# A change to a kernel

A Trainium2 kernel in raw Bass. Each change is traced through the code before it is run; then its result is given, and at the end why.

## The inputs

From the reference program:

~~~python
D_MODEL = 1024
BATCH = 1
SEQ = 1024
DEPTH = 1
PLE_DIM = 256
D_POOL = D_MODEL // 2
POOL_WINDOWS = (2, 4, 8, 16)
N_POOL_GROUPS = len(POOL_WINDOWS)
POOL_GROUP_DIM = D_POOL // N_POOL_GROUPS
SB_HEADS = 8
SB_HEAD_DIM = 64
D_SB = SB_HEADS * SB_HEAD_DIM
Q_BLOCK = 128
D_FF = ((8 * D_MODEL // 3 + 255) // 256) * 256
D_IN = D_POOL + 3 * D_SB + 2 * D_MODEL
RMS_EPS = 1e-6
ML_H = 4
ML_HD = D_MODEL // 8
ML_W = ML_H * ML_HD
ML_CONV = 4
ML_CHUNK = 64
ATT_H = 8
ATT_KV = 2
ATT_HD = 64
ATT_W = ATT_H * ATT_HD
WINDOW = 128
ATT_BLOCK = WINDOW
ROPE_THETA = 10000.0
MIX_W = ML_W + ATT_W
IN_COLS = 4 * ML_W + 2 * ML_H + ATT_W + 2 * ATT_KV * ATT_HD
D_FF_2 = 2816
FFN_CONV = 3
N_MOD = 6
_drawn_inputs = setup_inputs
def setup_inputs(seed=0):
    out = dict(first_inputs(seed))
    for name, value in second_inputs(seed + 1).items():
        if name != "x":
            out[name + "_2"] = value
    return out
def setup_inputs(seed=0):
    import zlib
    import numpy as np
    out = dict(_drawn_inputs(seed))
    spreads = {}
    factors = {'norm_mix': 4.479,
     'pool_scale': 6.354,
     'norm_ffn': 4.471,
     'norm_ple': 200.0,
     'norm_final': 2.759,
     'pre_mix_g_2': 3.991,
     'ml_conv_b_2': 64.0,
     'ml_i_b_2': 200.0,
     'ml_norm_g_2': 24.983,
     'attn_sinks_2': 51.912,
     'attn_norm_g_2': 15.416,
     'post_mix_g_2': 10.343,
     'pre_ffn_g_2': 2.919,
     'ffn_conv_b_2': 7.697,
     'post_ffn_g_2': 11.192}
    for name, (base, spread) in spreads.items():
        noise = np.random.default_rng([zlib.crc32(name.encode()), seed]).standard_normal(out[name].shape)
        drawn = base * np.exp(spread * noise) if base else spread * noise
        out[name] = __import__('jax').numpy.asarray(drawn.astype(out[name].dtype))
    for name, factor in factors.items():
        out[name] = (out[name] * factor).astype(out[name].dtype)
    return out
~~~

## The kernel

This version passes the check below. Parts that the changes do not touch are left out, as marked.

~~~python
from contextlib import ExitStack
import numpy as np
import concourse.bass as bass
from concourse import mybir
F32 = mybir.dt.float32
F32R = mybir.dt.float32r
BF16 = mybir.dt.bfloat16
ACT = mybir.ActivationFunctionType
ALU = mybir.AluOpType
AX = mybir.AxisListType
P = 128
T = 1024
D = 1024
KD = D // P
NB = T // P
HALF = 512
NH = T // HALF
# ... lines 18 to 22 left out
SB_DIM = 64
D_FF = 2816
KF = D_FF // P
PLE = 256
ML_H, ML_D = 4, 128
ML_CONV = 4
AT_H, AT_KV, AT_DIM = 8, 2, 64
FFN_CONV = 3
FFN_GROUP = 2
EXACT_FROM = 16.0
VEC = {}
def _columns():
    at = 0
# ... lines 36 to 51 left out
def constants():
# ... lines 53 to 61 left out
    k2 = np.arange(2 * P)[None, :]
    put("band_neg", np.where((k2 > p) & (k2 <= p + P), 0.0, NEG).astype(np.float32))
    put("later_neg", np.where(p > j, NEG, 0.0).astype(np.float32))
    half = AT_DIM // 2
# ... lines 66 to 78 left out
class Queue:
    def __init__(self, sem):
        self.sem, self.count, self.steps, self.passed = sem, 0, [], {}
    def wait(self, *tokens):
        for t in tokens:
            if t is None:
                continue
            if isinstance(t, list):
                self.wait(*t)
            elif self.passed.get(id(t[0]), 0) < t[1]:
                self.passed[id(t[0])] = t[1]
                self.steps.append(("wait", t[0], t[1]))
    def do(self, step, *tokens):
        self.wait(*tokens)
        self.steps.append(("do", step, None))
    def mark(self, step, *tokens):
        self.wait(*tokens)
        self.count += 1
        self.steps.append(("do", step, (self.sem, 1)))
        return (self.sem, self.count)
    def now(self):
        return (self.sem, self.count) if self.count else None
    def play(self, engine):
        for kind, a, b in self.steps:
            if kind == "wait":
                engine.wait_ge(a, b)
            else:
                made = a(engine)
                if b is not None:
                    made.then_inc(b[0], b[1])
class Buf:
    def __init__(self, ap, busy=None):
        self.ap, self.ready, self.busy = ap, [], list(busy or [])
    def written(self, *tokens):
        self.ready, self.busy = list(tokens), []
    def used(self, *tokens):
        self.busy += tokens
class Ring:
    def __init__(self, bufs):
        self.bufs, self.at = bufs, 0
    def take(self):
        b = self.bufs[self.at % len(self.bufs)]
        self.at += 1
        return b
def two_blocks(nc, io, stages=99):
    with ExitStack() as ctx:
        def sb_in(scope, name, shape, dt=F32):
            return scope.enter_context(nc.sbuf_tensor(name, shape, dt))
# ... lines 127 to 131 left out
        act = Queue(sem("s_scalar"))
        dve = Queue(sem("s_vector"))
        pe = Queue(sem("s_tensor"))
        pool = Queue(sem("s_gpsimd"))
        class Dma:
            def __init__(self, name):
                self.sem, self.count = sem(name), 0
            def start(self, queue, out, in_, *tokens):
                queue.wait(*tokens)
# ... lines 141 to 155 left out
        tmp_mem = sb("tmp_mem", [P, 2, T])
        norm_row = Buf(sb("norm_row", [P, T])[:, :])
        h_hi = sb("h_hi", [P, KD, T], F32R)
        h_lo = sb("h_lo", [P, KD, T], F32R)
        psum_mem = ctx.enter_context(nc.psum_tensor("psum_mem", [P, 8, HALF], F32))
        tmps = Ring([Buf(tmp_mem[:, i, :]) for i in range(2)])
        banks = [Buf(psum_mem[:, b, :]) for b in range(8)]
        class Pair:
            def __init__(self, i):
                self.i = i
                self.ap = psum_mem[:, 2 * i:2 * i + 2, :].rearrange("p a b -> p (a b)")
            @property
            def busy(self):
                return banks[2 * self.i].busy + banks[2 * self.i + 1].busy
            def half(self, n):
                return psum_mem[:, 2 * self.i + n, :]
            def written(self, *tokens):
                for b in (2 * self.i, 2 * self.i + 1):
                    banks[b].written(*tokens)
            @property
            def ready(self):
                return banks[2 * self.i].ready
            def used(self, *tokens):
                for b in (2 * self.i, 2 * self.i + 1):
                    banks[b].used(*tokens)
        pairs = Ring([Pair(i) for i in range(4)])
        def const(name, n=P, rows=P):
            return consts[0:rows, CONST[name]:CONST[name] + n]
# ... lines 184 to 187 left out
        def a_act(out, in_, func, *w, bias=0.0, scale=1.0):
            return act.mark(lambda e: e.activation(out, in_, func, bias=bias, scale=scale), *w)
        def a_copy(out, in_, *w):
            return act.mark(lambda e: e.copy(out, in_), *w)
        def v_copy(out, in_, *w):
            return dve.mark(lambda e: e.tensor_copy(out, in_), *w)
        def v_tt(out, a, b, op, *w):
            return dve.mark(lambda e: e.tensor_tensor(out, a, b, op), *w)
        def v_ts(out, a, s1, op0, *w, s2=None, op1=None):
            if op1 is None:
                return dve.mark(lambda e: e.tensor_scalar(out, a, s1, None, op0), *w)
            return dve.mark(lambda e: e.tensor_scalar(out, a, s1, s2, op0, op1), *w)
        def v_stt(out, a, s, b, op0, op1, *w):
            return dve.mark(lambda e: e.scalar_tensor_tensor(out=out, in0=a, scalar=s, in1=b, op0=op0, op1=op1), *w)
        def g_tt(out, a, b, op, *w):
            return pool.mark(lambda e: e.tensor_tensor(out, a, b, op), *w)
        def mm(out, lhsT, rhs, start, stop, *w):
            pe.do(lambda e: e.matmul(out, lhsT, rhs, start=start, stop=stop, skip_group_check=True), *w)
        def mm_mark(out, lhsT, rhs, start, stop, *w):
            return pe.mark(lambda e: e.matmul(out, lhsT, rhs, start=start, stop=stop, skip_group_check=True), *w)
        def transpose(out, in_, *w, rows=P):
            ident = consts[0:rows, CONST["ident"]:CONST["ident"] + rows]
            return pe.mark(lambda e: e.transpose(out, in_, ident), *w)
        def split(hi, lo, src, *w, bias=None):
            if bias is None:
                t_hi = a_copy(hi, src, *w)
                t_lo = v_tt(lo, src, hi.bitcast(F32), ALU.subtract, t_hi)
            else:
                t_hi = a_act(hi, src, ACT.Identity, *w, bias=bias)
                t_lo = v_stt(lo, src, bias, hi.bitcast(F32), ALU.add, ALU.subtract, t_hi)
            return [t_hi, t_lo]
# ... lines 219 to 263 left out
        class Weights:
            def __init__(self):
                self.raw = [Buf(w_raw[:, i, :]) for i in range(2)]
                self.dma = [Dma(f"w_load{i}") for i in range(2)]
                self.hi = [Buf(w_hi[:, i, :]) for i in range(2)]
                self.lo = [Buf(w_lo[:, i, :]) for i in range(2)]
                self.loaded = self.cut = self.taken = 0
            def load(self):
# ... lines 272 to 276 left out
                t = load(self.dma[i], self.raw[i].ap[:, 0:width], units[n][1], self.raw[i].busy)
                self.raw[i].written(t)
            def split(self):
                n, i = self.cut, self.cut % 2
                if n >= len(units):
                    return
                self.load()
                self.cut += 1
                width = units[n][1].shape[-1]
                raw, hi, lo = self.raw[i], self.hi[i], self.lo[i]
                t_hi = a_copy(hi.ap[:, 0:width], raw.ap[:, 0:width], raw.ready, hi.busy)
                t_lo = g_tt(lo.ap[:, 0:width], raw.ap[:, 0:width], hi.ap[:, 0:width].bitcast(F32), ALU.subtract,
                            t_hi, raw.ready, lo.busy)
                raw.used(t_hi, t_lo)
                hi.written(t_hi)
                lo.written(t_lo)
            def take(self, name):
                n, i = self.taken, self.taken % 2
                assert units[n][0] == name, (units[n][0], name)
                self.taken += 1
                while self.cut < self.taken:
                    self.split()
                return self.hi[i], self.lo[i]
            def ahead(self):
                while self.cut < min(self.taken + 1, len(units)):
                    self.split()
        weights = Weights()
        def project_steps(out, unit, blocks, rhs, waits):
            hi, lo = unit
            mark = None
            n = len(blocks)
            for k, b in enumerate(blocks):
                w_h, w_l = hi.ap[:, b * P:(b + 1) * P], lo.ap[:, b * P:(b + 1) * P]
                x_h, x_l, ready = rhs[k]
                for part, (w, x) in enumerate(((w_h, x_h), (w_h, x_l), (w_l, x_h))):
                    for half in range(NH):
                        cols = slice(half * HALF, (half + 1) * HALF)
                        last = k == n - 1 and part == 2
                        args = (out.half(half), w, x[:, cols], k == 0 and part == 0, last,
                                waits, ready, lo.ready if part == 2 else hi.ready)
                        if last and half == NH - 1:
                            mark = mm_mark(*args)
                        else:
                            mm(*args)
                yield
            hi.used(mark)
            lo.used(mark)
            out.written(mark)
        def one(name, rhs, blocks=tuple(range(KD)), unit=None):
            out = pairs.take()
            if unit is None:
                unit = weights.take(name)
                weights.ahead()
            for _ in project_steps(out, unit, blocks, rhs, out.busy):
                pass
            return out, out.ready[0]
        def two(names, rhs):
            outs, steps = [], []
            for name in names:
                out = pairs.take()
                outs.append(out)
                steps.append(project_steps(out, weights.take(name), tuple(range(KD)), rhs, out.busy))
            for _ in range(KD):
                for st in steps:
                    next(st)
            for st in steps:
                for _ in st:
                    pass
            weights.ahead()
            return [(out, out.ready[0]) for out in outs]
# ... lines 347 to 352 left out
        t_ib = v_copy(ident_bf[:, :], const("ident"), t_const)
        t_cb = v_copy(causal_bf[:, :], const("causal_neg"), t_const)
        t_bb = v_copy(band_bf[:, :], const("band_neg", 2 * P), t_const)
        for q in (pe, act, dve, pool):
            q.wait(t_const, t_vec)
        pe.wait(t_ib, t_cb, t_bb)
        h_busy = [[] for _ in range(KD)]
        h_ready = [[] for _ in range(KD)]
        def h_rhs(ks=range(KD)):
            return [(h_hi[:, k, :], h_lo[:, k, :], h_ready[k]) for k in ks]
        def h_used(mark):
            for k in range(KD):
                h_busy[k].append(mark)
        class SquareSum:
# ... lines 367 to 369 left out
            def add(self, ap, ready, scale=1.0):
                row = self.row
                self.n += 1
                if self.n == 1 and not self.out:
                    self.total = t_sq = a_act(row.ap, ap, ACT.Square, ready, row.busy, scale=scale)
                    return t_sq
                t = tmps.take()
                t_sq = a_act(t.ap, ap, ACT.Square, ready, t.busy, scale=scale)
# ... lines 378 to 382 left out
                else:
                    add = v_tt if self.n >= KD - 1 else g_tt
# ... lines 385 to 387 left out
            def sum_partitions(self, out, ap, start, stop, *w):
                return [mm_mark(out.half(half), const("ones"), ap[:, half * HALF:(half + 1) * HALF], start, stop,
                                out.busy if start else None, *w) for half in range(NH)]
            def inverse(self, eps=EPS, total=None):
                row, total, out, square = self.row, total or self.total, self.out, tmps.take()
# ... lines 393 to 396 left out
                out.written(*total)
                eps_ap = eps_col[:, 0:1] if eps == EPS else eps_col[:, 1:2]
                marks, made = [], []
                for half in range(NH):
                    cols = slice(half * HALF, (half + 1) * HALF)
                    r, v, sq = row.ap[:, cols], out.half(half), square.ap[:, cols]
                    t = a_act(r, v, ACT.Ln, total[half], row.busy,
                              bias=eps_ap, scale=1.0 / D)
                    t_r = a_act(r, r, ACT.Exp, t, scale=-0.5)
                    t = a_act(sq, r, ACT.Square, t_r, square.busy, scale=(0.5 / D) ** 0.5)
                    t = v_stt(sq, v, D * eps, sq, ALU.add, ALU.mult, t)
                    marks.append(t)
                    made.append(dve.mark((lambda r, sq: lambda e: e.scalar_tensor_tensor(
                        out=r, in0=sq, scalar=1.5, in1=r, op0=ALU.subtract, op1=ALU.mult, reverse0=True))(r, sq), t))
                out.used(*marks)
                square.written(*marks)
                square.used(*made)
                row.written(*made)
        eps_col = sb("eps_col", [P, 2])
        t_eps = [dve.mark(lambda e: e.memset(eps_col[:, 0:1], EPS)),
                 dve.mark(lambda e: e.memset(eps_col[:, 1:2], EPS * EPS))]
        act.wait(t_eps)
        def scaled_to_h(k, c, g):
            t_hi = a_act(h_hi[:, k, :], c.ap, ACT.Copy, c.ready, h_busy[k], scale=g)
            t_lo = v_stt(h_lo[:, k, :], c.ap, g, h_hi[:, k, :].bitcast(F32), ALU.mult, ALU.subtract, t_hi,
                         h_busy[k])
            c.used(t_hi, t_lo)
            h_ready[k], h_busy[k] = [t_hi, t_lo], []
        def unscale(out, ps, *w, factor=1.0, rows=slice(0, P)):
            if factor == 1.0:
                t = v_tt(out, ps.ap[rows, :], norm_row.ap[rows, :], ALU.mult, norm_row.ready, *w)
            else:
                t = v_stt(out, ps.ap[rows, :], factor, norm_row.ap[rows, :], ALU.mult, ALU.mult, norm_row.ready, *w)
            norm_row.used(t)
            return t
        def normed_to_h(chunks, row, gains, shifts):
            for k, c in enumerate(chunks):
                t = tmps.take()
                t_h = v_stt(t.ap, c.ap, gains(k), row.ap, ALU.mult, ALU.mult, c.ready, row.ready, t.busy)
                c.used(t_h)
                t.written(t_h)
                made = split(h_hi[:, k, :], h_lo[:, k, :], t.ap, t_h, h_busy[k], bias=shifts(k))
                t.used(*made)
                h_ready[k], h_busy[k] = made, []
        def load_x(scope, name, source, busy):
            mem = sb_in(scope, name, [P, KD, T])
            chunks = []
            for k in range(KD):
                c = Buf(mem[:, k, :])
                c.written(load(dma_x[k], c.ap, source[k], busy))
                chunks.append(c)
            return chunks
        def finish(chunks):
            for k, c in enumerate(chunks):
                t = out_dma.start(sync, io["out"][k], c.ap, c.ready)
            sync.wait(t)
        weights.split()
        weights.split()
        scope = ExitStack()
        x = load_x(scope, "x_first", io["x"], None)
        total = SquareSum(norm_row)
        for k, c in enumerate(x):
            scaled_to_h(k, c, vec("norm_mix", k))
            c.used(total.add(c.ap, c.ready))
        first_qk = two(("w_qkv", "w_qkv"), h_rhs())
        total.inverse()
        scope.close()
        outer = ExitStack()
        yb_hi = sb_in(outer, "yb_hi", [P, 4, T], F32R)
        yb_lo = sb_in(outer, "yb_lo", [P, 4, T], F32R)
        attn = ExitStack()
        free = fence()
# ... lines 469 to 629 stand in the diff
                sums(tiles[i - 2])
# ... lines 631 to 637 stand in the diff
        ya_hi = sb_in(outer, "ya_hi", [P, 4, T], F32R)
        ya_lo = sb_in(outer, "ya_lo", [P, 4, T], F32R)
        pool_scope = ExitStack()
        PAD = 16
        u_mem = [sb_in(pool_scope, f"u_mem{i}", [P, PAD + T]) for i in range(3)]
        pl_hi = [Buf(sb_in(pool_scope, f"pl_hi{i}", [P, T], F32R)[:, :]) for i in range(2)]
        pl_lo = [Buf(sb_in(pool_scope, f"pl_lo{i}", [P, T], F32R)[:, :]) for i in range(2)]
        t_zero = [dve.mark((lambda o: lambda e: e.memset(o, 0.0))(u[:, 0:PAD])) for u in u_mem]
        u_busy = []
        ya_ready = []
        def map_group(g):
            hi, lo = pl_hi[g % 2], pl_lo[g % 2]
            ps, mark = one("w_pool", [(hi.ap, lo.ap, [hi.ready, lo.ready])], (0,))
            hi.used(mark)
            lo.used(mark)
            s = tmps.take()
            t = v_ts(s.ap, ps.ap, vec("pool_scale", g), ALU.mult, mark, s.busy)
            ps.used(t)
            s.written(t)
            made = split(ya_hi[:, g, :], ya_lo[:, g, :], s.ap, t)
            s.used(*made)
            ya_ready.append(made)
        for g, window in enumerate(WINDOWS):
            ps, mark = one("w_u", h_rhs())
            h_used(mark)
            u, a, b = u_mem
            t = unscale(u[:, PAD:], ps, mark, u_busy)
            ps.used(t)
            src, width = u, 1
            dst = a
            t = v_tt(dst[:, PAD:], src[:, PAD:], src[:, PAD - 1:PAD - 1 + T], ALU.add, t, t_zero)
            width = 2
            while width < window:
                src, dst = dst, (b if dst is a else a)
                t = v_tt(dst[:, PAD:], src[:, PAD:], src[:, PAD - width:PAD - width + T], ALU.add, t)
                width *= 2
            s = tmps.take()
            t1 = v_ts(s.ap, dst[:, PAD:], 1.0 / window, ALU.mult, t, s.busy)
            t1 = v_tt(s.ap[:, 0:window], dst[:, PAD:PAD + window],
                      consts[:, CONST["inv_count"] + 16 * g:CONST["inv_count"] + 16 * g + window], ALU.mult, t1)
            t1 = v_tt(s.ap, s.ap, u[:, PAD:], ALU.subtract, t1)
            s.written(t1)
            hi, lo = pl_hi[g % 2], pl_lo[g % 2]
            made = split(hi.ap, lo.ap, s.ap, t1, hi.busy, lo.busy)
            s.used(*made)
            hi.written(made[0])
            lo.written(made[1])
            u_busy = made
            if g > 0:
                map_group(g - 1)
        merged_ready = []
        def merged_to_h(k):
            t_hi = a_copy(h_hi[:, k, :], merged[:, k, :], merged_ready[k], h_busy[k])
            sub = g_tt if k % 3 == 2 else v_tt
            t_lo = sub(h_lo[:, k, :], merged[:, k, :], h_hi[:, k, :].bitcast(F32), ALU.subtract, t_hi, h_busy[k],
                       merged_ready[k])
            h_ready[k], h_busy[k] = [t_hi, t_lo], []
        rhs_b = [(yb_hi[:, k, :], yb_lo[:, k, :], yb_split[k]) for k in range(4)]
        for m in range(KD):
            products = [one("w_ga", h_rhs()), one("w_gb", h_rhs())]
            h_used(products[1][1])
            if m == 0:
                map_group(3)
                pool_scope.close()
                free = fence()
                dve.wait(free)
                merged = sb_in(outer, "merged", [P, KD, T])
            gates = []
            for ps, mark in products:
                g = tmps.take()
                t = unscale(g.ap, ps, mark, g.busy)
                ps.used(t)
                t = a_act(g.ap, g.ap, ACT.Sigmoid, t)
# ... lines 711 to 717 left out
            ps, mark = one("w_ba", rhs_a, tuple(range(4)))
# ... lines 719 to 721 left out
            ps, mark = one("w_bb", rhs_b, tuple(range(4)))
            t2 = v_tt(g_b.ap, g_b.ap, ps.ap, ALU.mult, mark, g_b.ready)
            ps.used(t2)
            t3 = v_tt(merged[:, m, :], merged[:, m, :], g_b.ap, ALU.add, t, t2)
            g_b.used(t3)
            merged_ready.append(t3)
# ... lines 728 to 732 left out
        total = SquareSum(norm_row)
        for m in range(KD):
            ps, mark = one("w_out", h_rhs())
            h_used(mark)
# ... lines 737 to 746 left out
        def feed_forward(names, activate, add, start):
            with ExitStack() as s:
# ... lines 749 to 751 left out
                act.wait(free)
                dve.wait(free)
                ready = [[None] * FFN_GROUP for _ in range(2)]
                busy = [[], []]
                for g in range(n_groups + 1):
                    if g < n_groups:
                        side = g % 2
                        for i in range(FFN_GROUP):
                            t = activate(g * FFN_GROUP + i, start if g + i == 0 else None)
                            made = split(hid_hi[side][:, i, :], hid_lo[side][:, i, :], t.ap, t.ready, busy[side])
                            t.used(*made)
                            ready[side][i] = made
                    if g > 0:
                        side = (g - 1) % 2
                        rhs = [(hid_hi[side][:, i, :], hid_lo[side][:, i, :], ready[side][i])
                               for i in range(FFN_GROUP)]
                        for half in range(2):
                            unit = weights.take("w_down")
                            weights.ahead()
                            for mi in range(4):
                                m = 4 * half + mi
                                ps, mark = one("w_down", rhs, tuple(mi * FFN_GROUP + i for i in range(FFN_GROUP)), unit)
                                add(g - 1, m, ps, mark)
                        busy[side] = [mark]
        def gated_chunk(i, start):
            if start:
                (ps, mark), (ps2, mark2) = two(("w_gate", "w_up"), h_rhs())
                start()
            else:
                ps, mark = one("w_gate", h_rhs())
            h_used(mark)
            s = tmps.take()
            t = unscale(s.ap, ps, mark, s.busy)
            ps.used(t)
            t = a_act(s.ap, s.ap, ACT.Silu, t)
            t = v_tt(s.ap, s.ap, norm_row.ap, ALU.mult, norm_row.ready, t)
            norm_row.used(t)
            if not start:
                ps2, mark2 = one("w_up", h_rhs())
            h_used(mark2)
# ... lines 792 to 808 left out
        def cut_p(k):
            t = tmps.take()
            t_in = p_dma.start(sync, t.ap, io["p"][k], free, t.busy)
            made = split(p_hi[:, k, :], p_lo[:, k, :], t.ap, t_in)
            t.written(t_in)
            t.used(*made)
            rhs_p.append((p_hi[:, k, :], p_lo[:, k, :], made))
        ada = ExitStack()
        ada_raw = Ring([Buf(sb_in(ada, f"ada_raw{i}", [P, 1024])[:, :], free) for i in range(2)])
# ... lines 818 to 820 left out
        t_c = a_act(c_silu[:, :], vec("c", 0, KD), ACT.Silu, free)
        mod_ready = []
        def modulation_steps():
            for part in range(6):
                for k in range(KD):
                    n = part * KD + k
                    raw = ada_raw.take()
                    t = ada_dma[n % 2].start(sync, raw.ap, io["w_ada"][part, k], raw.busy)
                    raw.written(t)
                    if k == 0:
                        t = v_ts(ada_sum.ap, raw.ap, c_silu[:, 0:1], ALU.mult, t, t_c, ada_sum.busy)
                    else:
                        t = v_stt(ada_sum.ap, raw.ap, c_silu[:, k:k + 1], ada_sum.ap, ALU.mult, ALU.add, t,
                                  ada_sum.ready)
                    raw.used(t)
                    ada_sum.written(t)
                    yield
                out = pairs.take()
                for j in range(KD):
                    mark = mm_mark(out.ap[:, j:j + 1], ada_sum.ap[:, j * P:(j + 1) * P], const("ones", 1), True, True,
# ... lines 841 to 856 left out
        def park(chunks, ks=range(KD)):
            done = []
# ... lines 859 to 867 left out
        for _ in modulation:
# ... lines 869 to 875 left out
        act.wait(t, mod_ready)
        dve.wait(t)
# ... lines 878 to 882 left out
        dve.wait(free)
        act.wait(free)
        pool.wait(free)
# ... lines 886 to 889 left out
        for m in range(KD):
            if m % 4 == 0:
                unit = weights.take("w_pp")
# ... lines 893 to 908 left out
            t2 = v_tt(x[m].ap, x[m].ap, s.ap, ALU.add, t, x[m].ready, x[m].busy)
# ... lines 910 to 920 left out
        plain_row.busy = [t]
# ... lines 922 to 929 left out
        for q in (act, dve, pool):
            q.wait(free)
# ... lines 932 to 940 left out
        at = ExitStack()
# ... lines 942 to 953 left out
        def rotate(s, ps, mark):
            raw = rope_in.take()
# ... lines 956 to 959 left out
            for half in range(NH):
                cols = slice(half * HALF, (half + 1) * HALF)
# ... lines 962 to 970 left out
            else:
                t = v_tt(w.ap, raw.ap, w.ap, ALU.add, t_s, t_c)
                for g in range(AT_KV):
                    for par in range(2):
                        pad = k_pad[g][par]
                        t1 = v_copy(pad.ap[head_rows(par), :], w.ap[head_rows(g), :], t)
# ... lines 977 to 999 left out
        ps, mark = one("w_v_at", h_rhs())
        h_used(mark)
        rotate(4, *previous)
        for _ in turn_steps(ps, mark, pairs.take(), lambda ap, m: v_at.written(
                a_copy(v_at.ap.rearrange("p (b d) -> p b d", b=NB), ap, m)) or v_at.ready[0]):
            pass
        turn.close()
        def value_and_gate_steps():
            for s in range(8, 17):
                unit = weights.take("w_ml" if s < 16 else "w_gates")
# ... lines 1010 to 1026 left out
        filler = value_and_gate_steps()
        at_scale = AT_DIM ** -0.5
        free = fence()
        for q in (act, dve):
            q.wait(free)
# ... lines 1032 to 1042 left out
        def attend_scores(n, g):
            first = P if n == 0 else 0
# ... lines 1045 to 1048 left out
            ts = []
            for hh in range(HG):
                h = g * HG + hh
                bank, off = banks[hh // 2], (hh % 2) * 2 * P
                pad = k_pad[g][h % 2]
# ... lines 1054 to 1161 left out
        for _ in filler:
# ... lines 1163 to 1165 left out
        for q in (act, dve, pool):
            q.wait(free)
# ... lines 1168 to 1184 left out
        def gate_steps():
# ... lines 1186 to 1201 left out
            I, NF, B, G, CM, M, W, X = (g_mem[:, i, :] for i in range(8))
# ... lines 1203 to 1259 left out
        for _ in gating:
# ... lines 1261 to 1272 left out
        for q in (act, dve, pool):
            q.wait(free)
# ... lines 1275 to 1415 left out
        parts = chunk_scores(0, d[0])
# ... lines 1417 to 1444 left out
        for q in (act, dve, pool):
            q.wait(free)
# ... lines 1447 to 1483 left out
        act.wait(free)
        dve.wait(free)
# ... lines 1486 to 1528 left out
        done = []
        normed_sum(y, x, total,
                   lambda k: done.append(out_dma.start(sync, io["out"][k], x[k].ap, x[k].ready)))
        sync.wait(done[-1])
# ... lines 1533 to 1552 left out
def stripes(w, first=0, last=None, k=KD, m=1):
# ... lines 1554 to 1585 left out
    def put(name, value, rows=P):
# ... lines 1587 to 1618 left out
~~~

## The check

Each version is built for the chip and then run in the instruction-level simulator with its race detector on. The run must end, and the outputs must be finite and agree with the reference within bounds. A version can fail by a data race, a semaphore race, a deadlock, NaN or inf, wrong values, a read of memory that it has not written, or a refusal by the build. The simulator fills memory that was never written with NaN and refuses most reads of bytes that still belong to an earlier tile.

## Change 1, to the kernel above

~~~diff
--- before.py
+++ after.py
@@ -469,161 +469,230 @@
         act.wait(free)
         dve.wait(free)
         pool.wait(free)
-        pads = [[Buf(sb_in(attn, f"q_pad{i}{par}", [P, T])[:, :]) for par in range(2)] for i in range(2)]
-        k_feat = [Buf(sb_in(attn, f"k_feat{i}", [P, T])[:, :]) for i in range(2)]
-        v_tok = [Buf(sb_in(attn, f"v_tok{i}", [P, T])[:, :]) for i in range(2)]
-        pad_zero = []
-        for side in pads:
-            for par in range(2):
-                other = slice(64, 128) if par == 0 else slice(0, 64)
-                pad_zero.append(dve.mark((lambda o: lambda e: e.memset(o, 0.0))(side[par].ap[other, :])))
-        pe.wait(pad_zero)
-        proj_pair = Pair(3)
+        def halves(mem):
+            return [Buf(mem[:, i * HALF:(i + 1) * HALF]) for i in range(NH)]
+        q_both = [halves(sb_in(attn, f"q_both{par}", [P, T], F32R)) for par in range(2)]
+        k_twice = [halves(sb_in(attn, f"k_twice{par}", [P, T], F32R)) for par in range(2)]
+        k_low = halves(sb_in(attn, "k_low", [P, T], F32R))
+        v_parts = [sb_in(attn, f"v_parts{i}", [P, NB, 2, P], F32R) for i in range(2)]
+        v_ready, v_busy = [[], []], [[], []]
+        q_raw, k_raw = (halves(tmp_mem[:, i, :]) for i in range(2))
+        v_raw = Buf(sb_in(attn, "v_raw", [P, HALF])[:, :])
+        z_banks, proj_bank, o_banks, c_banks = Ring(banks[0:3]), banks[3], banks[4:6], banks[6:8]
         def head_rows(par):
             return slice(64 * par, 64 * par + 64)
-        def take_q(j, ps, mark):
-            done = []
+        def norm_half(half):
+            return norm_row.ap[:, half * HALF:(half + 1) * HALF]
+        def take_raw(dst, src, half, factor, mark):
+            d = dst[half]
+            t = v_stt(d.ap, src.ap, factor, norm_half(half), ALU.mult, ALU.mult, mark, d.busy, norm_row.ready)
+            norm_row.used(t)
+            src.used(t)
+            d.written(t)
+        def cut_q(half):
+            raw = q_raw[half]
             for par in range(2):
-                rows, pad = head_rows(par), pads[j % 2][par]
-                t = unscale(pad.ap[rows, :], ps, mark, pad.busy, factor=SB_DIM ** -0.5, rows=rows)
-                pad.written(t)
-                done.append(t)
-            ps.used(*done)
-        def take_k(j, ps, mark):
-            k = k_feat[j % 2]
-            t = unscale(k.ap, ps, mark, k.busy)
-            ps.used(t)
-            k.written(t)
-        def take_v(j, ps, mark):
-            v_t, v = tmps.take(), v_tok[j % 2]
-            t = unscale(v_t.ap, ps, mark, v_t.busy)
-            ps.used(t)
-            v_t.written(t)
+                rows, other, b = head_rows(par), head_rows(1 - par), q_both[par][half]
+                t_hi = a_copy(b.ap[rows, :], raw.ap[rows, :], raw.ready, b.busy)
+                t_lo = v_tt(b.ap[other, :], raw.ap[rows, :], b.ap[rows, :].bitcast(F32), ALU.subtract, t_hi)
+                b.written(t_hi, t_lo)
+                raw.used(t_hi, t_lo)
+        def cut_k(half):
+            raw, low = k_raw[half], k_low[half]
+            lows = []
+            for par in range(2):
+                rows, other, b = head_rows(par), head_rows(1 - par), k_twice[par][half]
+                t_hi = a_copy(b.ap[rows, :], raw.ap[rows, :], raw.ready, b.busy)
+                t_2 = a_copy(b.ap[other, :], raw.ap[rows, :])
+                lows.append(v_tt(low.ap[rows, :], raw.ap[rows, :], b.ap[rows, :].bitcast(F32), ALU.subtract, t_hi,
+                                 low.busy))
+                b.written(t_hi, t_2)
+                raw.used(t_2, lows[-1])
+            low.written(*lows)
+        def take_v(j, src, half, mark, turned):
+            t = v_tt(v_raw.ap, src.ap, norm_half(half), ALU.mult, mark, v_raw.busy, norm_row.ready)
+            norm_row.used(t)
+            src.used(t)
+            v_raw.written(t)
             yield
-            for b in range(NB):
-                mark = transpose(ps.ap[:, b * P:(b + 1) * P], v_t.ap[:, b * P:(b + 1) * P], t, ps.busy)
-            v_t.used(mark)
-            ps.written(mark)
-            t = a_copy(v.ap, ps.ap, mark, v.busy)
-            ps.used(t)
-            v.written(t)
+            for b in range(4):
+                mark = transpose(turned.ap[:, b * P:(b + 1) * P], v_raw.ap[:, b * P:(b + 1) * P], t, turned.busy)
+            v_raw.used(mark)
+            turned.written(mark)
+            side = j % 2
+            keys = turned.ap.rearrange("p (b h d) -> p b h d", b=4, h=2)
+            outs = [v_parts[side][:, 4 * half:4 * half + 4, par, :] for par in range(2)]
+            t_hi = [a_copy(outs[par][:, :, head_rows(par)], keys[:, :, par, :], mark, v_busy[side])
+                    for par in range(2)]
+            t_lo = [v_tt(outs[par][:, :, head_rows(1 - par)], keys[:, :, par, :],
+                         outs[par][:, :, head_rows(par)].bitcast(F32), ALU.subtract, t_hi) for par in range(2)]
+            turned.used(*t_lo)
+            v_ready[side] += t_hi + t_lo
         def qkv_steps(j):
             for part in range(3):
                 unit = weights.take("w_qkv")
                 weights.ahead()
-                yield from project_steps(proj_pair, unit, tuple(range(KD)), h_rhs(), proj_pair.busy)
-                mark = proj_pair.ready
-                h_used(mark[0])
-                if part == 0:
-                    take_q(j, proj_pair, mark)
-                elif part == 1:
-                    take_k(j, proj_pair, mark)
-                else:
-                    yield from take_v(j, proj_pair, mark)
-        e_ring = Ring([Buf(sb_in(attn, f"e_tile{i}", [P, HALF])[:, :]) for i in range(3)])
-        sp_ring = Ring([Buf(sb_in(attn, f"sp_tile{i}", [P, HALF])[:, :]) for i in range(3)])
-        a_ring = Ring([Buf(sb_in(attn, f"a_tile{i}", [P, HALF])[:, :]) for i in range(3)])
-        acc = [[Buf(sb_in(attn, f"acc{par}{i}", [P, HALF])[:, :]) for i in range(2)] for par in range(2)]
-        zbanks = Ring([banks[i] for i in range(4)])
+                hi, lo = unit
+                for half in range(NH):
+                    cols = slice(half * HALF, (half + 1) * HALF)
+                    busy = proj_bank.busy
+                    for k in range(KD):
+                        w_h, w_l = hi.ap[:, k * P:(k + 1) * P], lo.ap[:, k * P:(k + 1) * P]
+                        x_h, x_l = h_hi[:, k, cols], h_lo[:, k, cols]
+                        mm(proj_bank.ap, w_h, x_h, k == 0, False, busy, h_ready[k], hi.ready)
+                        mm(proj_bank.ap, w_h, x_l, False, False)
+                        mark = mm_mark(proj_bank.ap, w_l, x_h, False, k == KD - 1, lo.ready)
+                        yield
+                    proj_bank.written(mark)
+                    if part == 0:
+                        take_raw(q_raw, proj_bank, half, SB_DIM ** -0.5, mark)
+                    elif part == 1:
+                        take_raw(k_raw, proj_bank, half, 1.0, mark)
+                    else:
+                        if half == 0:
+                            v_ready[j % 2] = []
+                        yield from take_v(j, proj_bank, half, mark, proj_bank)
+                hi.used(mark)
+                lo.used(mark)
+                h_used(mark)
+        def tile_ring(name, n, dt=F32):
+            return Ring([Buf(sb_in(attn, f"{name}{i}", [P, HALF], dt)[:, :]) for i in range(n)])
+        sp_ring = tile_ring("softplus", 3)
+        sp_hi_ring, sp_lo_ring = tile_ring("softplus_hi", 2, F32R), tile_ring("softplus_lo", 2, F32R)
+        a_ring = tile_ring("weight", 2)
+        a_hi_ring, a_lo_ring = tile_ring("weight_hi", 2, F32R), tile_ring("weight_lo", 2, F32R)
+        minus_tri = sb_in(attn, "minus_tri_r", [P, P], F32R)
+        minus_ones = sb_in(attn, "minus_ones_r", [P, P], F32R)
+        pe.wait(v_copy(minus_tri[:, :], const("minus_tri")), v_copy(minus_ones[:, :], const("minus_ones")))
         yb_split = [[] for _ in range(4)]
         act.do(lambda e: e.preload_act_table_set("natural_log_exp_and_others"))
         def score(tile):
             j, par, g, kb, c0, n = tile["at"]
-            z = tile["z"] = zbanks.take()
-            pad, k = pads[j % 2][par], k_feat[j % 2]
-            mark = mm_mark(z.ap[:, 0:n], k.ap[:, kb * P:(kb + 1) * P],
-                           pad.ap[:, g * HALF + c0:(g + 1) * HALF], True, not tile["diag"],
-                           z.busy, pad.ready, k.ready)
+            z = tile["z"] = z_banks.take()
+            rows, keys = head_rows(par), slice((kb % 4) * P, (kb % 4 + 1) * P)
+            q, k2, kl = q_both[par][g], k_twice[par][kb // 4], k_low[kb // 4]
+            mm(z.ap[:, 0:n], k2.ap[:, keys], q.ap[:, c0:HALF], True, False, z.busy, q.ready, k2.ready)
+            mark = mm_mark(z.ap[:, 0:n], kl.ap[rows, keys], q.ap[rows, c0:HALF], False, not tile["diag"], kl.ready)
             if tile["diag"]:
                 mark = mm_mark(z.ap[:, 0:P], ident_bf[:, :], causal_bf[:, :], False, True)
-            pad.used(mark)
-            k.used(mark)
+            for b in (q, k2, kl):
+                b.used(mark)
             z.written(mark)
         def softplus(tile):
             n, z = tile["at"][5], tile["z"]
-            e_t, sp_t = e_ring.take(), sp_ring.take()
-            tile["sp"] = sp_t
-            t1 = v_ts(e_t.ap[:, 0:n], z.ap[:, 0:n], EXACT_FROM, ALU.min, z.ready, e_t.busy)
-            t2 = a_act(e_t.ap[:, 0:n], e_t.ap[:, 0:n], ACT.Exp, t1)
-            t3 = a_act(e_t.ap[:, 0:n], e_t.ap[:, 0:n], ACT.Ln, t2, bias=1.0)
-            tile["ln"] = (e_t, t3)
+            sp = tile["sp"] = sp_ring.take()
+            t = v_ts(sp.ap[:, 0:n], z.ap[:, 0:n], EXACT_FROM, ALU.min, z.ready, sp.busy)
+            t = a_act(sp.ap[:, 0:n], sp.ap[:, 0:n], ACT.Exp, t)
+            sp.written(a_act(sp.ap[:, 0:n], sp.ap[:, 0:n], ACT.Ln, t, bias=1.0))
         def softplus_end(tile):
-            n, z, sp_t = tile["at"][5], tile["z"], tile["sp"]
-            e_t, t3 = tile["ln"]
-            t4 = v_tt(sp_t.ap[:, 0:n], e_t.ap[:, 0:n], z.ap[:, 0:n], ALU.max, t3, sp_t.busy)
-            e_t.written(t3)
-            e_t.used(t4)
-            sp_t.written(t4)
-            z.ready = [t4]
+            n, z, sp = tile["at"][5], tile["z"], tile["sp"]
+            hi, lo = tile["parts"] = sp_hi_ring.take(), sp_lo_ring.take()
+            t = v_tt(sp.ap[:, 0:n], sp.ap[:, 0:n], z.ap[:, 0:n], ALU.max, sp.ready)
+            z.ready = [t]
+            t_hi = a_copy(hi.ap[:, 0:n], sp.ap[:, 0:n], t, hi.busy)
+            t_lo = g_tt(lo.ap[:, 0:n], sp.ap[:, 0:n], hi.ap[:, 0:n].bitcast(F32), ALU.subtract, t, t_hi, lo.busy)
+            sp.written(t)
+            sp.used(t_hi, t_lo)
+            hi.written(t_hi)
+            lo.written(t_lo)
         def sums(tile):
+            n, z = tile["at"][5], tile["z"]
+            hi, lo = tile["parts"]
+            mm(z.ap[:, 0:n], minus_tri[:, :], hi.ap[:, 0:n], False, False, hi.ready, z.ready)
+            mark = mm_mark(z.ap[:, 0:n], minus_tri[:, :], lo.ap[:, 0:n], False, True, lo.ready)
+            hi.used(mark)
+            lo.used(mark)
+            z.written(mark)
+        def carry(tile):
             j, par, g, kb, c0, n = tile["at"]
-            z, sp_t = tile["z"], tile["sp"]
-            old, new = acc[par]
-            first = kb == 4 * g + 3
-            wide = P if tile["diag"] else 0
-            mark = mm_mark(z.ap[:, 0:n], const("minus_tri"), sp_t.ap[:, 0:n], False, first, sp_t.ready, z.ready)
-            if not first:
-                mark = mm_mark(z.ap[:, wide:n], const("minus_ones"), old.ap[:, c0 + wide:HALF], False, True, old.ready)
-                old.used(mark)
-            sp_t.used(mark)
-            z.written(mark)
-            if kb > 0:
-                tokens = []
-                if wide:
-                    tokens.append(pool.mark(
-                        lambda e: e.tensor_copy(new.ap[:, c0:c0 + P], sp_t.ap[:, 0:P]), sp_t.ready, new.busy))
-                if not first:
-                    tokens.append(g_tt(new.ap[:, c0 + wide:HALF], old.ap[:, c0 + wide:HALF], sp_t.ap[:, wide:n],
-                                       ALU.add, sp_t.ready, old.ready, new.busy))
-                    old.used(tokens[-1])
-                sp_t.used(*tokens)
-                new.written(*tokens)
-                acc[par] = [new, old]
+            (hi, lo), c = tile["parts"], c_banks[par]
+            if kb == 0:
+                return
+            mm(c.ap[:, c0:HALF], minus_ones[:, :], hi.ap[:, 0:n], kb == 4 * g + 3, False, c.busy)
+            mark = mm_mark(c.ap[:, c0:HALF], minus_ones[:, :], lo.ap[:, 0:n], False, True)
+            hi.used(mark)
+            lo.used(mark)
+            c.written(mark)
         def weigh(tile):
-            n, z = tile["at"][5], tile["z"]
-            a_t = tile["a"] = a_ring.take()
-            t = a_act(a_t.ap[:, 0:n], z.ap[:, 0:n], ACT.Exp, z.ready, a_t.busy)
-            z.used(t)
-            a_t.written(t)
+            j, par, g, kb, c0, n = tile["at"]
+            z, c = tile["z"], c_banks[par]
+            a = tile["a"] = a_ring.take()
+            new = P if tile["diag"] else 0
+            ts = []
+            if n > new:
+                t = (v_copy if par else a_copy)(a.ap[:, new:n], c.ap[:, c0 + new:HALF], c.ready, a.busy)
+                c.used(t)
+                ts.append(v_tt(a.ap[:, new:n], a.ap[:, new:n], z.ap[:, new:n], ALU.add, t, z.ready))
+            if new:
+                ts.append(v_copy(a.ap[:, 0:P], z.ap[:, 0:P], z.ready, a.busy))
+            z.used(*ts)
+            a.written(a_act(a.ap[:, 0:n], a.ap[:, 0:n], ACT.Exp, ts))
+        def cut_weight(tile):
+            j, par, g, kb, c0, n = tile["at"]
+            a = tile["a"]
+            hi, lo = tile["a_parts"] = a_hi_ring.take(), a_lo_ring.take()
+            t_hi = v_copy(hi.ap[:, 0:n], a.ap[:, 0:n], a.ready, hi.busy)
+            t_lo = g_tt(lo.ap[:, 0:n], a.ap[:, 0:n], hi.ap[:, 0:n].bitcast(F32), ALU.subtract, t_hi, a.ready, lo.busy)
+            a.used(t_hi, t_lo)
+            hi.written(t_hi)
+            lo.written(t_lo)
         def mix(tile):
             j, par, g, kb, c0, n = tile["at"]
-            a_t, o, v = tile["a"], banks[4 + par], v_tok[j % 2]
-            mark = mm_mark(o.ap[:, c0:HALF], v.ap[:, kb * P:(kb + 1) * P], a_t.ap[:, 0:n],
-                           kb == 4 * g + 3, kb == 0, a_t.ready, v.ready, o.busy if kb == 4 * g + 3 else None)
-            a_t.used(mark)
-            v.used(mark)
+            (hi, lo), o, side = tile["a_parts"], o_banks[par], j % 2
+            v = v_parts[side][:, kb, par, :]
+            first = kb == 4 * g + 3
+            mm(o.ap[:, c0:HALF], v, hi.ap[:, 0:n], first, False, hi.ready, v_ready[side], o.busy if first else None)
+            mark = mm_mark(o.ap[:, c0:HALF], v, lo.ap[:, 0:n], False, kb == 0, lo.ready)
+            hi.used(mark)
+            lo.used(mark)
+            v_busy[side] = [mark]
             if kb == 0:
                 o.written(mark)
                 rows, cols = head_rows(par), slice(g * HALF, (g + 1) * HALF)
-                made = split(yb_hi[rows, j, cols], yb_lo[rows, j, cols], o.ap[rows, :], mark)
-                o.used(*made)
+                y = sp_ring.take()
+                t = a_copy(y.ap[rows, :], o.ap[head_rows(1 - par), :], mark, y.busy)
+                t = v_tt(y.ap[rows, :], y.ap[rows, :], o.ap[rows, :], ALU.add, t)
+                o.used(t)
+                y.written(t)
+                made = split(yb_hi[rows, j, cols], yb_lo[rows, j, cols], y.ap[rows, :], t)
+                y.used(*made)
                 yb_split[j] += made
         tiles = []
         for j in range(4):
-            for g in range(NH):
+            for g in reversed(range(NH)):
                 for kb in range(4 * g + 3, -1, -1):
                     for par in range(2):
                         c0 = max(0, kb - 4 * g) * P
                         tiles.append({"at": (j, par, g, kb, c0, HALF - c0), "diag": kb >= 4 * g})
+        per_pair = len(tiles) // 4
         (ps_q, mark_q), (ps_k, mark_k) = first_qk
         h_used(mark_k)
-        ps, mark = one("w_qkv", h_rhs())
-        h_used(mark)
-        take_q(0, ps_q, mark_q)
-        take_k(0, ps_k, mark_k)
-        for _ in take_v(0, ps, mark):
-            pass
+        ps_v, mark_v = one("w_qkv", h_rhs())
+        h_used(mark_v)
+        def bank_of(pair, half):
+            return banks[2 * pair.i + half]
+        for half in (1, 0):
+            take_raw(q_raw, bank_of(ps_q, half), half, SB_DIM ** -0.5, mark_q)
+            take_raw(k_raw, bank_of(ps_k, half), half, 1.0, mark_k)
+            cut_q(half)
+            cut_k(half)
+        for half in (1, 0):
+            for _ in take_v(0, bank_of(ps_v, half), half, mark_v, banks[6 + half]):
+                pass
         filler = iter(())
-        for i in range(len(tiles) + 4):
+        for i in range(len(tiles) + 5):
+            j, step = divmod(i, per_pair)
             if i < len(tiles):
-                if i % (len(tiles) // 4) == 0:
+                if step == 0:
                     for _ in filler:
                         pass
-                    j = tiles[i]["at"][0]
                     filler = qkv_steps(j + 1) if j < 3 else iter(())
                 score(tiles[i])
                 softplus(tiles[i])
                 next(filler, None)
+            if 0 <= i - 3 < len(tiles):
+                carry(tiles[i - 3])
+                cut_weight(tiles[i - 3])
             if 0 <= i - 1 < len(tiles):
                 softplus_end(tiles[i - 1])
             if 0 <= i - 2 < len(tiles):
@@ -631,7 +700,19 @@
                 weigh(tiles[i - 2])
             if 0 <= i - 4 < len(tiles):
                 mix(tiles[i - 4])
+            next(filler, None)
+            if j < 3 and step == 18:
+                cut_q(1)
+            if j < 3 and step == 19:
+                cut_k(1)
+            if 0 < j < 4 and step == 1:
+                cut_k(0)
+            if 0 < j < 4 and step == 2:
+                cut_q(0)
         attn.close()
+        proj_pair = Pair(3)
+        for b, t_ in zip(tmps.bufs, (0, 1)):
+            b.busy = []
         free = fence()
         for q in (act, dve, pool):
             q.wait(free)
~~~

### Trace

1. The hunks in order.
 - `pads`, `k_feat`, `v_tok` become `q_both`, `k_twice`, `k_low` (halves, F32R), `v_parts` [P, 8, 2, 128] and `v_raw`. `q_raw` and `k_raw` alias `tmp_mem`. Banks become z 0-2, projection 3, o 4-5, c 6-7.
 - `take_q`, `take_k` and `take_v` become `take_raw`, `cut_q`, `cut_k` and a half-wide `take_v`. `qkv_steps` runs per half in one bank.
 - The tile rings change: softplus 3, its hi/lo 2 each, weight 2, its hi/lo 2 each; `minus_tri` and `minus_ones` get F32R copies.
 - `score` to `mix` are rewritten; `carry` and `cut_weight` are new.
 - The tile order puts g=1 first; the loop runs 5 extra trips with timed cuts.
 - After `attn.close()`, `proj_pair` is rebuilt and the `tmps` busy lists are cleared.

2. Aliasing of `tmp_mem`. `q_raw` starts with an empty busy list. Could the `square` tile of `total.inverse()` still be in use? That use is on act and dve, before `free = fence()`; act, dve and pool then wait on `free`. No printed attention line takes from `tmps`. At the end the cleared lists are followed by a new fence and `q.wait(free)` for act, dve and pool. The fence body is left out; the printed waits use it as a full one. Closed by those waits.

3. Start-up banks. Each `take_raw` does `src.used(t)`, so every bank read is recorded whatever pair it came from. In `take_v(0, bank_of(ps_v, half), half, mark_v, banks[6 + half])` the transposes wait for `t` and `turned.busy`. If source and target are one bank, `t` protects the old value. Then act reads twice, and both `t_lo` wait for the list `t_hi`, so act and dve never read that bank together, which the Trainium skill's PSUM page calls a collision. `turned.used(*t_lo)` guards the first `carry`.

4. Score algebra. `q_both[par]` holds q_hi in `rows` and q_lo in `other`; `k_twice` holds k_hi in both. The full product gives k_hi·q_hi + k_hi·q_lo, and the 64-row product adds k_lo·q_hi. All 128 rows of every half are written before the first score. `t_2` has no waits of its own, but it follows `t_hi` on act, which waited for `raw.ready` and `b.busy`.

5. Operand legality. `cut_q` writes partitions 64-127 from inputs at 0-63: both SBUF inputs start in the same quadrant, so the Vector page's two-quadrant hang does not apply; only the output is shifted, as in `v_copy(pad.ap[head_rows(par), :], w.ap[head_rows(g), :], t)`. The K=64 matmul has both operands at partition 0 or 64. Could two row tiles meet in one bank? Each z bank receives a single 64-row product per tile, and the next parity takes another bank; three tiles later the other parity reuses the bank, but its first product waits for `z.busy`, whose `weigh` tokens come after the `sums` mark. No DVE instruction has two PSUM inputs, and `g_tt` sees only SBUF.

6. Filler schedule. A pair has 16+8 = 24 tiles, thus 48 `next` calls. `qkv_steps` yields 3·2·8+2 = 50 times; the rest drains at the next step 0. `take_raw` runs on resume 9 (q half 0, step 4), 17 (q half 1, step 8), 25 (k half 0, step 12), 33 (k half 1, step 16). `cut_q(1)` and `cut_k(1)` at steps 18 and 19 come after those, and after the g=1 scores of steps 0-15. `cut_k(0)` at step 1 precedes its first use at step 8; `cut_q(0)` at step 2 precedes use at 16. Is `q_raw` half 0 overwritten before it is cut? Its next write is at step 4, after step 2; `k_raw` half 0 is rewritten only at step 12. The cuts happen for j=0,1,2 and j=1,2,3 respectively, so all three later pairs are served.

7. V sides. For pair 2, `v_ready[0] = []` is set about resume 41 of pair 1 (step 20), while the last mixes of pair 0 end at step 3. Act's copies wait for `v_busy[side]`, the last PE mark of that side. The first mix of pair 1, at step 4, follows the step-0 drain, so `v_ready[1]` is complete.

8. z ring, trip i. `score(i)` reuses the bank of tile i-3, weighed on trip i-1, and waits for `z.busy`. `softplus` does not record its read, but `softplus_end` sets `z.ready = [t]`, a later dve token, and `sums` waits for it. The order is score, read, read, sums, weigh.

9. hi/lo rings of two. On trip i `carry(i-3)` is emitted first and `softplus_end(i-1)` then takes that same slot; its writes wait for `hi.busy`, which holds the `sums` and `carry` marks. `cut_weight(i-3)` takes the slot of tile i-5, mixed on trip i-1. The weight ring: `weigh(i-2)` reuses the slot cut on trip i-1. All recorded.

10. `y = sp_ring.take()` moves a three-slot ring. With s(i-1)=0 and s(i)=1: the mix takes 2, s(i+1) takes 0, `softplus_end(i)` finishes with 1, and the second mix takes 1. Does a live tile lose its slot? Only the most recently taken one is unfinished at each mix, and it is not chosen. s(i+2) then takes 2 and waits for the split of y.

11. Carry values. Tiles of one parity are two apart. `weigh(i)` on trip i+2 follows `carry(i-2)` on trip i+1 and precedes `carry(i)` on i+3. For g=1, kb=7: `start` is true, columns 384-511 are written. kb=6: columns 256-383 have clear bits and are overwritten, 384-511 accumulate; `weigh` reads only from `c0 + new` = 384. kb=4 reads from 128; kb=3 reads all 512, covered by kb=4. The lo product finds bits set and adds. The next group's start waits for `c.busy`. Each c and o bank holds one open group, so `first_mm` clears no other.

12. Mix. `v_parts` puts V_hi in `rows` and V_lo in `other`, so o's two halves hold both parts; act copies the other half, then `v_tt` adds after `t`, and `o.used(t)` guards the next start. `yb_split[j]` collects every part.

13. Deadlock. Every token is made by an instruction emitted earlier, and queues play in order, so no cycle of queue waits can form. Ring takes never block at build.

14. Space: the attention scope goes from 58 to 65 KiB. With `yb` it is 97 KiB, against 96 KiB for `yb`, `ya` and `merged` together in the passing version. Left-out allocations prevent a full total; growth over a known peak is 1 KiB.

15. Weighing. The riskiest new access is the reuse of two-slot softplus parts while `carry` still reads them; it is closed by `carry(tiles[i - 3])` being emitted before `softplus_end`, with its mark in `hi.busy`. The shared `sp_ring` is next and closes too. Remaining doubt lies in unprinted space and builder rules. The forecast is that the version passes.

Verdict before the run: it passes the check (chance of passing: 88 in 100).

### Result

The version passed the check.

## Why change 1 passed

A near version failed with a data race:

~~~text
PsumBankConflict: PSUM bank conflict (core 0): DVE READ(psum_mem) and the earlier Activation READ(psum_mem) both use PSUM bank 7, partitions 0-31, and nothing orders them: the earlier instruction is Activation instruction #40 and engine DVE is only synchronized with Activation instructions through #39.
Prior Instruction I-1133 : ACT TensorCopy out=[dt.float32r@v_parts0_set+1216:[[2048, 128], [256, 4], [1, 64]]] in=[dt.float32@psum_mem_set+3648:[[4096, 128], [128, 4], [1, 64]]]  update:S[s_scalar]++1
[cut]
~~~

From that version to this one (the hunks that bear on the fault; 3 others are left out):

~~~diff
--- before.py
+++ after.py
@@ -522,11 +522,11 @@
             side = j % 2
             keys = turned.ap.rearrange("p (b h d) -> p b h d", b=4, h=2)
-            for par in range(2):
-                out = v_parts[side][:, 4 * half:4 * half + 4, par, :]
-                hi, lo = out[:, :, head_rows(par)], out[:, :, head_rows(1 - par)]
-                t_hi = a_copy(hi, keys[:, :, par, :], mark, v_busy[side])
-                t_lo = v_tt(lo, keys[:, :, par, :], hi.bitcast(F32), ALU.subtract, t_hi)
-                turned.used(t_hi, t_lo)
-                v_ready[side] += [t_hi, t_lo]
+            outs = [v_parts[side][:, 4 * half:4 * half + 4, par, :] for par in range(2)]
+            t_hi = [a_copy(outs[par][:, :, head_rows(par)], keys[:, :, par, :], mark, v_busy[side])
+                    for par in range(2)]
+            t_lo = [v_tt(outs[par][:, :, head_rows(1 - par)], keys[:, :, par, :],
+                         outs[par][:, :, head_rows(par)].bitcast(F32), ALU.subtract, t_hi) for par in range(2)]
+            turned.used(*t_lo)
+            v_ready[side] += t_hi + t_lo
         def qkv_steps(j):
             for part in range(3):
@@ -623,14 +619,13 @@
             a = tile["a"] = a_ring.take()
             new = P if tile["diag"] else 0
+            ts = []
             if n > new:
                 t = (v_copy if par else a_copy)(a.ap[:, new:n], c.ap[:, c0 + new:HALF], c.ready, a.busy)
                 c.used(t)
-                t = v_tt(a.ap[:, new:n], a.ap[:, new:n], z.ap[:, new:n], ALU.add, t, z.ready)
-                z.used(t)
-                t = a_act(a.ap[:, new:n], a.ap[:, new:n], ACT.Exp, t)
+                ts.append(v_tt(a.ap[:, new:n], a.ap[:, new:n], z.ap[:, new:n], ALU.add, t, z.ready))
             if new:
-                t = a_act(a.ap[:, 0:P], z.ap[:, 0:P], ACT.Exp, z.ready, a.busy)
-                z.used(t)
-            a.written(t)
+                ts.append(v_copy(a.ap[:, 0:P], z.ap[:, 0:P], z.ready, a.busy))
+            z.used(*ts)
+            a.written(a_act(a.ap[:, 0:n], a.ap[:, 0:n], ACT.Exp, ts))
         def cut_weight(tile):
             j, par, g, kb, c0, n = tile["at"]
~~~

The place that could break most easily is the V turn, where ScalarE and VectorE both read one PSUM bank, `turned`. `t_hi` is now a list of both `a_copy` marks, and each `v_tt` in `t_lo` waits for that whole list. No ScalarE read of the bank is therefore open when VectorE starts reading it. `turned.used(*t_lo)` is enough, because `t_lo` comes after `t_hi`.

The near version looped over `par`. The subtraction for the first parity waited only for its own copy, while the second copy, already issued on ScalarE, read the same bank. Its message says this: bank 7, a DVE read against Activation instruction #40, with DVE "only synchronized with Activation instructions through #39". The prior instruction writes `v_parts0_set` from `psum_mem_set`, which is that second copy; likely the DVE read is the first parity's `v_tt`.

The rule comes from the message and from the PSUM page: two engines on one bank and quadrant collide, read against read included.

The same edit makes `weigh` read z with VectorE only. In the near version a diagonal tile with `n > new` read z with both engines, but in order: the `Exp` of `z.ap[:, 0:P]` came on the act queue after the `Exp` that waited for that `v_tt`. This part of the edit therefore removes no conflict that the printed lines show.

On a chip. No chip run of this version is shown, and a pass in the simulator leaves that open.

The trace in hindsight. Step 3 decided it: both `t_lo` wait for the list `t_hi`, so the two engines never read `turned` together, exactly what the near version lacked. Step 15 ranked the two-slot parts as riskiest; the near run points to the V turn, but the ring claim itself holds.

Recounted: 24 tiles a pair, 48 calls against 50 yields, resumes 9, 17, 25 and 33 at steps 4, 8, 12 and 16, resume 41 at step 20, 65 against 58 KiB in the attention scope; all agree.

Step 2 rested on the left-out fence body and step 14 on left-out allocations. The pass settles the space doubt for the build, and the builder-rule doubt of step 15.

To carry over. When ScalarE and VectorE both read one PSUM bank in a split over parities, check that every VectorE read and every ScalarE read of that bank are ordered by a wait, also against a copy that stands later in the code, and not only against the read's own operand's copy.
